# A change to a kernel

A Trainium2 kernel in Tile for eight cores. Each change is traced through the code before it is run; then its result is given, and at the end why.

## The inputs

From the reference program:

~~~python
D_MODEL = 1024
BATCH = 1
SEQ = 1024
DEPTH = 1
D_MIX = D_MODEL
D_CONV = D_MIX // 2
CONV_GROUPS = 8
D_GLA = D_MIX - D_CONV
GLA_HEADS = 4
HEAD_V = D_GLA // GLA_HEADS
HEAD_K = HEAD_V // 2
D_GLA_K = GLA_HEADS * HEAD_K
GATE_RANK = 16
GATE_NORMALIZER = 16.0
CHUNK = 64
D_FF = 2816
CONV_WIDTH = 3
EPS = 1e-6
SPLIT_SIZES = (D_CONV, D_CONV, D_CONV,
               D_GLA_K, D_GLA_K, D_GLA, D_GLA,
               GATE_RANK, GATE_RANK)
D_IN = sum(SPLIT_SIZES)
kernel_name = "hybrid_shortconv_gla_convffn_encoder"
_drawn_inputs = setup_float32
def setup_float32(seed: int = 0) -> dict:
    key = jax.random.key(0)
    ks = jax.random.split(key, 20)
    f32 = jnp.float32
    nrm = lambda k, shape, scale: jax.random.normal(k, shape, f32) * scale
    gain = lambda k, shape: 1.0 + 0.05 * jax.random.normal(k, shape, f32)
    return {
        "x": jax.random.normal(ks[0], (BATCH, SEQ, D_MODEL), f32),
        "norm_mix_pre": gain(ks[1], (DEPTH, D_MODEL)),
        "norm_mix_post": gain(ks[2], (DEPTH, D_MODEL)),
        "norm_ffn_pre": gain(ks[3], (DEPTH, D_MODEL)),
        "norm_ffn_post": gain(ks[4], (DEPTH, D_MODEL)),
        "w_in": nrm(ks[5], (DEPTH, D_MODEL, D_IN), D_MODEL ** -0.5),
        "conv_a": nrm(ks[6], (DEPTH, CONV_WIDTH, D_CONV), CONV_WIDTH ** -0.5),
        "gate_up_fwd": nrm(ks[7], (DEPTH, GATE_RANK, D_GLA_K), GATE_RANK ** -0.5),
        "gate_bias_fwd": nrm(ks[8], (DEPTH, D_GLA_K), 0.1),
        "gate_up_bwd": nrm(ks[9], (DEPTH, GATE_RANK, D_GLA_K), GATE_RANK ** -0.5),
        "gate_bias_bwd": nrm(ks[10], (DEPTH, D_GLA_K), 0.1),
        "gla_head_norm": gain(ks[11], (DEPTH, HEAD_V)),
        "w_out": nrm(ks[12], (DEPTH, D_MIX, D_MODEL), D_MIX ** -0.5),
        "w_up": nrm(ks[13], (DEPTH, D_MODEL, 2 * D_FF), D_MODEL ** -0.5),
        "conv_ffn": nrm(ks[14], (DEPTH, CONV_WIDTH, 2 * D_FF), CONV_WIDTH ** -0.5),
        "w_down": nrm(ks[15], (DEPTH, D_FF, D_MODEL), D_FF ** -0.5),
    }
def setup_float32(seed=0):
    import zlib
    import numpy as np
    out = dict(_drawn_inputs(seed))
    spreads = {}
    factors = {'gate_bias_fwd': 4.621, 'gate_bias_bwd': 4.306}
    for name, (base, spread) in spreads.items():
        noise = np.random.default_rng([zlib.crc32(name.encode()), seed]).standard_normal(out[name].shape)
        drawn = base * np.exp(spread * noise) if base else spread * noise
        out[name] = jnp.asarray(drawn.astype(out[name].dtype))
    for name, factor in factors.items():
        out[name] = (out[name] * factor).astype(out[name].dtype)
    return out
def setup_inputs():
    return {k: jnp.asarray(v).astype(jnp.bfloat16) for k, v in setup_float32(0).items()}
~~~

## The kernel

This version passes the check below. Parts that the changes do not touch are left out, as marked.

~~~python
import math
import concourse.bass as bass
from concourse import mybir
from concourse.libnrt import (
    TRN2_NUM_CORES_PER_NODE,
    PhysicalAddress,
    get_dma_mask_from_physical,
    logical_to_physical_core_id,
)
from concourse.kernels.custom_comms.operand import DstId, remote_transfer
BF = mybir.dt.bfloat16
F32 = mybir.dt.float32
ACT = mybir.ActivationFunctionType
OP = mybir.AluOpType
ET = mybir.EngineType
P = 128
T = 1024
D = 1024
KT = 8
DFF = 2816
HF = DFF // 2
NF = HF // P
EPS = 1e-6
OWN = 130
OWX = 132
def input_shard_spec():
    return {
        "gate_up_fwd": (None, None, ("core_a", "core_b")),
        "gate_up_bwd": (None, None, ("core_a", "core_b")),
        "gate_bias_fwd": (None, ("core_a", "core_b")),
        "gate_bias_bwd": (None, ("core_a", "core_b")),
    }
class Peers:
    def __init__(self, arm):
        self.r = arm.logical % 8
        self.base = arm.logical - self.r
        self.par = arm.node_id_4 & 1
        self.me = arm.pa.phys
    def phys(self, r):
        return logical_to_physical_core_id(self.base + r, self.par, trn_type="TRN2")
    def mask(self, r):
        return get_dma_mask_from_physical(self.me, self.phys(r))
    def mask_from(self, a, b):
        return get_dma_mask_from_physical(self.phys(a), self.phys(b))
    def send(self, r, mask, sem, src, dst):
        pa = PhysicalAddress.from_phys(self.phys(r))
        return remote_transfer(
            dst_ids=[DstId(rid=pa.rid, pnc=pa.pnc)],
            dma_engine_mask=mask,
            remote_sem=sem.sem,
            src=src,
            dst=dst,
        )
    def spread(self, n=2):
        taken, masks = 0, {}
        order = sorted(range(8), key=lambda d: bin(self.mask(d)).count("1"))
        for d in order:
            free = self.mask(d) & ~taken
            mine = [e for e in range(16) if free >> e & 1][:n]
            assert len(mine) == n
            masks[d] = sum(1 << e for e in mine)
            taken |= masks[d]
        return masks
def kernel(tc, ins, outs):
# ... lines 65 to 76 left out
    with contextlib.ExitStack() as st:
# ... lines 78 to 84 left out
        def ps(shape, dt=F32):
            return psum.tile(shape, dt, tag="ps", name="ps")
        mst = contextlib.ExitStack()
        mix = mst.enter_context(tc.sbuf_pool(name="mix", bufs=1))
        def after(inst, other):
            tc.add_manual_dep(
                inst.ins, other.ins.name,
                mybir.DependencyInfo(mybir.DependencyClass.Sync, mybir.DependencyReason.DATA),
                reason="bounded prefetch",
            )
        xts = []
        for i in range(8):
            if i == 4:
                xw = act.tile([P, D], BF, name="xw")
                nc.sync.dma_start(out=xw[:], in_=x[bass.ds(pid * P, P), :])
            xt = mix.tile([P, D], BF, tag="xt", bufs=8, name="xt")
            nc.sync.dma_start(out=xt[:], in_=x[i * P:(i + 1) * P, :])
            xts.append(xt)
        prowA = const.tile([10, P], BF, name="prowA")
        wr = mix.tile([P, KT, 224], BF, tag="wr", name="wr")
# ... lines 105 to 111 left out
        warm = mix.tile([P, D], BF, tag="junk", bufs=1, name="junk")
        nc.vector.memset(warm[:], 0.0)
        wps = ps([P, 512])
        for _ in range(10):
            nc.tensor.matmul(wps[:], warm[:, 0:P], warm[:, 0:512], start=True, stop=True)
        ident = const.tile([P, P], BF, name="ident")
        nc.gpsimd.memset(ident[:], 1.0)
# ... lines 119 to 122 left out
        prow = const.tile([96, P], BF, name="prow")
        gup = const.tile([32, P], BF, name="gup")
# ... lines 125 to 131 left out
        w2 = wts.tile([P, KT, 2048], BF, tag="wbig", name="w2")
# ... lines 133 to 145 left out
        gpost = const.tile([P, D], BF, name="gpost")
        nc.sync.dma_start(out=gpost[:], in_=ins["norm_ffn_post"][0:1, :].broadcast_to([P, D]))
        wo = wts.tile([P, KT, D], BF, tag="wmid", name="wo")
        wo_v = w_out.rearrange("(k p) c -> p k c", p=P)
# ... lines 150 to 152 left out
        wug = wts.tile([P, KT, HF], BF, name="wug")
        wuv = wts.tile([P, KT, HF], BF, name="wuv")
        w_up_k = w_up.rearrange("(k p) c -> p k c", p=P)
        def bounded(inst, n=3):
            after(inst, pieces[-n])
            pieces.append(inst)
        held = []
        for c0 in range(0, HF, 256):
            n = min(256, HF - c0)
            for wt, o0 in ((wug, 0), (wuv, DFF)):
                d_ = nc.sync.dma_start(out=wt[:, :, c0:c0 + n], in_=w_up_k[:, :, bass.ds(u * HF + (o0 + c0), n)])
                bounded(d_)
                if len(pieces) == 14:
                    held.append(d_)
        ones_d = const.tile([P, P], BF, name="ones_d")
        nc.vector.memset(ones_d[:], 1.0 / D)
        ones_e = const.tile([P, P], BF, name="ones_e")
        nc.vector.memset(ones_e[:], 1.0 / P)
        sgn = const.tile([P, 2], F32, name="sgn")
# ... lines 172 to 175 left out
        epsc = const.tile([P, 1], F32, name="epsc")
        nc.vector.memset(epsc[:], EPS)
        mhalf = const.tile([P, 1], F32, name="mhalf")
        nc.vector.memset(mhalf[:], -0.5)
        lnq = const.tile([P, 1], F32, name="lnq")
        nc.vector.memset(lnq[:], math.log(0.125))
        g_pre_t = const.tile([P, 8], F32, name="g_pre_t")
        g_pre = g_pre_t[:]
        pB = const.tile([P, 2], F32, name="pB")
        bias = pB[:, 0:1]
        hnorm = pB[:, 1:2]
        def gpre():
            ptp = ps([P, 8], BF)
            nc.tensor.transpose(ptp[:], prowA[0:8, :], ident[0:8, 0:8])
            nc.vector.tensor_copy(g_pre_t[:], ptp[:])
        def biases():
            ptb = ps([P, 10], BF)
            nc.tensor.transpose(ptb[:], prowA[:], ident[0:10, 0:10])
            nc.vector.tensor_copy(pB[:], ptb[:, 8:10])
        def rsqrt1(dst, src):
            nc.gpsimd.tensor_scalar(dst, src, EPS, 0.0, OP.add, OP.add)
            nc.gpsimd.tensor_tensor(dst, dst, mhalf[:], OP.pow)
        def rsqrt(dst, src, eps, tmp=None):
            t_ = dst if tmp is None else tmp
            nc.scalar.activation(t_, src, ACT.Ln, bias=epsc[:] if eps else 0.0)
            nc.scalar.activation(dst, t_, ACT.Exp, scale=-0.5)
        o_got = act.tile([P, 4, OWN], BF, name="o_got")
        h2 = act.tile([P, KT, OWN], BF, name="h2")
        g_got = act.tile([P, NF, P], BF, name="g_got")
# ... lines 205 to 209 left out
        def arms():
            return tc.SwitchCoreId([ET.Pool], n=TRN2_NUM_CORES_PER_NODE)
        wa = wts.tile([P, KT, 352], BF, name="wa")
        def wv():
            nc.vector.tensor_tensor(
                wa[:, :, 0:96], wr[:, :, 0:96], g_pre.unsqueeze(2).broadcast_to([P, KT, 96]), OP.mult)
        def wqk():
            for a in range(2):
                nc.gpsimd.tensor_tensor(
                    wa[:, :, 96 + 128 * a:224 + 128 * a].rearrange("p k (d f) -> p k d f", d=2),
                    wr[:, :, 96 + 64 * a:160 + 64 * a].unsqueeze(2).broadcast_to([P, KT, 2, 64]),
                    g_pre.unsqueeze(2).unsqueeze(3).broadcast_to([P, KT, 2, 64]), OP.mult)
        xT = act.tile([P, KT, T + 4], BF, tag="xT", name="xT")
        nc.vector.memset(xT[:, :, 0:2], 0.0)
        nc.vector.memset(xT[:, :, T + 2:T + 4], 0.0)
        ms = const.tile([P, 9], F32, name="ms")
        rs = const.tile([P, 9], F32, name="rs")
        vtok = mix.tile([P, 8, 64], BF, name="vtok")
        lrT = mix.tile([32, T + 1], BF, name="lrT")
        nc.vector.memset(lrT[:, 0:1], 0.0)
        X = mix.tile([P, T], F32, name="X")
        Xc = X[:].rearrange("p (c t) -> p c t", t=P)
        q_in = mix.tile([P, T], BF, name="q_in")
        k_in = mix.tile([P, T], BF, name="k_in")
        ktok = mix.tile([P, 8, P], BF, name="ktok")
        lnx = const.tile([P, 9], F32, name="lnx")
# ... lines 236 to 239 left out
        def stats(i, eng=nc.scalar):
            src = xts[i] if i < 8 else xw
            vec = eng is nc.vector
            junk = mix.tile([P, D], BF, tag="junkv" if vec and i < 8 else "junk", bufs=1, name="junk")
            if vec:
                nc.vector.scalar_tensor_tensor(junk[:], src[:], 1.0 / D, src[:], OP.mult, OP.mult, accum_out=ms[:, i:i + 1])
            else:
                nc.scalar.activation(junk[:], src[:], ACT.Square, scale=1.0 / 32, accum_out=ms[:, i:i + 1])
        def roots(i, n=1):
            rsqrt(rs[:, i:i + n], ms[:, i:i + n], EPS, tmp=lnx[:, i:i + n])
        def transp(i):
            xt = xts[i]
            tp = ps([P, KT, P], BF)
            for k in range(KT):
                nc.tensor.transpose(tp[:, k, :], xt[:, k * P:(k + 1) * P], ident[:])
            nc.vector.tensor_copy(xT[:, :, 2 + i * P:2 + (i + 1) * P], tp[:])
        def vlm(i):
            vl = ps([P, 96])
            for k in range(KT):
                nc.tensor.matmul(vl[:], xT[:, k, 2 + i * P:2 + (i + 1) * P], wa[:, k, 0:96], start=k == 0, stop=k == KT - 1)
            vls[i] = vl
        def lrt_(i):
            lrt = mix.tile([P, 32], BF, tag="lrt", bufs=3, name="lrt")
            nc.scalar.activation(lrt[:], vls[i][:, 64:96], ACT.Copy, scale=rs[:, i:i + 1])
            lrts[i] = lrt
        def vt(i):
            nc.vector.tensor_scalar(vtok[:, i, :], vls[i][:, 0:64], rs[:, i:i + 1], rs[:, i:i + 1], OP.mult, OP.mult)
        def lrm(i):
            hf = i // 4
            if i % 4 == 0:
                lrps[hf] = ps([32, 512], BF)
            nc.tensor.transpose(lrps[hf][:, (i % 4) * P:(i % 4 + 1) * P], lrts[i][:], ident[:])
            if i % 4 == 3:
                nc.scalar.copy(lrT[:, 1 + hf * 512:1 + (hf + 1) * 512], lrps[hf][:])
        def qkm(hf, a, k0, k1):
            if k0 == 0:
                qk[2 * hf + a] = ps([P, 512])
            for k in range(k0, k1):
                nc.tensor.matmul(
                    qk[2 * hf + a][:], wa[:, k, 96 + 128 * a:224 + 128 * a],
                    xT[:, k, 2 + hf * 512:2 + (hf + 1) * 512], start=k == 0, stop=k == KT - 1)
        pres = [None] * 2
        eqk = [None] * 2
        def prem(hf):
            pre = ps([P, 512])
            nc.tensor.matmul(pre[0:64, :], gup[:, 0:64], lrT[:, 1 + hf * 512:513 + hf * 512], start=True, stop=True)
            nc.tensor.matmul(pre[64:128, :], gup[:, 64:128], lrT[:, hf * 512:512 + hf * 512], start=True, stop=True)
            pres[hf] = pre
        abs_, mns = [None] * 2, [None] * 2
        def gate_act(hf):
            ab = mix.tile([P, 512], F32, tag="ab", bufs=2, name="ab")
            nc.scalar.activation(ab[:], pres[hf][:], ACT.Abs, bias=bias)
            nc.scalar.activation(ab[:], ab[:], ACT.Exp, scale=-1.0)
            nc.scalar.activation(ab[:], ab[:], ACT.Ln, bias=1.0)
            abs_[hf] = ab
        def gate_min(hf):
            mn = mix.tile([P, 512], F32, tag="mn", bufs=2, name="mn")
            nc.vector.tensor_scalar(mn[:], pres[hf][:], bias, 0.0, OP.add, OP.min)
            mns[hf] = mn
        def gate_scan(hf):
            sl = slice(hf * 512, (hf + 1) * 512)
            mn = mns[hf]
            nc.vector.tensor_tensor_scan(
                X[:, sl], mn[:], abs_[hf][:], 0.0 if hf == 0 else X[:, 511:512], OP.add, OP.subtract)
            dd = mn[:].rearrange("p (c t) -> p c t", t=P)
            nc.vector.tensor_tensor(
                dd, Xc[:, 4 * hf:4 * hf + 4, :],
                Xc[:, 4 * hf:4 * hf + 4, 64:65].broadcast_to([P, 4, P]), OP.subtract,
            )
        def gate_exp(hf):
            eq = mix.tile([P, 512], BF, tag="ee", bufs=3, name="eq")
            ek = mix.tile([P, 512], BF, tag="ee", bufs=3, name="ek")
            nc.scalar.activation(ek[:], mns[hf][:], ACT.Exp, scale=sgn[:, 1:2])
            nc.scalar.activation(eq[:], mns[hf][:], ACT.Exp, scale=sgn[:, 0:1], bias=lnq[:])
            eqk[hf] = (eq, ek)
        def kscaled(hf):
            sl = slice(hf * 512, (hf + 1) * 512)
            eq, ek = eqk[hf]
            nc.vector.tensor_tensor(k_in[:, sl], qk[2 * hf + 1][:], ek[:], OP.mult)
        def qscaled(hf):
            sl = slice(hf * 512, (hf + 1) * 512)
            eq, ek = eqk[hf]
            nc.vector.tensor_tensor(q_in[:, sl], qk[2 * hf][:], eq[:], OP.mult)
        def ktm(hf):
            kt = ps([P, 4, P], BF)
            for c in range(4):
                nc.tensor.transpose(kt[:, c, :], k_in[:, (4 * hf + c) * P:(4 * hf + c + 1) * P], ident[:])
            nc.scalar.copy(ktok[:, 4 * hf:4 * hf + 4, :], kt[:])
        am = mix.tile([P, 2, 8, P], BF, tag="wr", name="am")
        scs = {}
        def scm(hf, d):
            sc = ps([P, 4, P])
            for c in range(4):
                cs = slice((4 * hf + c) * P, (4 * hf + c + 1) * P)
                nc.tensor.matmul(sc[:, c, :], k_in[64 * d:64 * d + 64, cs], q_in[64 * d:64 * d + 64, cs], start=True, stop=True)
            scs[hf, d] = sc
        def amc(hf, d):
            dst = am[:, d, 4 * hf:4 * hf + 4, :]
            if d == 0:
                nc.scalar.copy(dst, scs[hf, d][:])
            else:
                nc.vector.tensor_copy(dst, scs[hf, d][:])
            sg = 1 if d == 0 else -1
            nc.gpsimd.affine_select(
                out=dst, in_=dst, pattern=[[0, 4], [sg, P]], compare_op=OP.is_ge,
                fill=0.0, base=0, channel_multiplier=-sg,
            )
        hO = act.tile([P, KT, OWX], BF, name="hO")
        xo = act.tile([P, KT, OWX], BF, name="xo")
        xwn = mix.tile([P, D], BF, tag="xt", bufs=8, name="xt")
        def own_scale():
            nc.vector.tensor_scalar(xwn[:], xw[:], rs[:, 8:9], 0.0, OP.mult, OP.add)
        def own_T():
            tp = ps([P, KT, P], BF)
            for k in range(KT):
                nc.tensor.transpose(tp[:, k, :], xwn[:, k * P:(k + 1) * P], ident[:])
            return tp
        def own_evac(tp):
            nc.vector.tensor_tensor(
                hO[:, :, 2:130], tp[:], g_pre.unsqueeze(2).broadcast_to([P, KT, P]), OP.mult)
        xh = const.tile([P, KT, 2, 2], BF, name="xh")
        sqh = const.tile([P, KT, 4], BF, name="sqh")
        Rh = const.tile([P, 4], F32, name="Rh")
        def halo():
            nc.gpsimd.tensor_copy(xh[:, :, 0, :], xT[:, :, bass.ds(pid * P, 2)])
            nc.gpsimd.tensor_copy(xh[:, :, 1, :], xT[:, :, bass.ds(pid * P + 130, 2)])
            xf = xh[:].rearrange("p k a b -> p k (a b)")
            nc.gpsimd.tensor_tensor(sqh[:], xf, xf, OP.mult)
            nc.gpsimd.tensor_tensor(xf, xf, g_pre.unsqueeze(2).broadcast_to([P, KT, 4]), OP.mult)
        def halo_root():
            mh = ps([P, 4])
            for k in range(KT):
                nc.tensor.matmul(mh[:], ones_d[:], sqh[:, k, :], start=k == 0, stop=k == KT - 1)
            rsqrt(Rh[:], mh[:], EPS)
        def halo_fin():
            nc.gpsimd.tensor_tensor(hO[:, :, 0:2], xh[:, :, 0, :], Rh[:, 0:2].unsqueeze(1).broadcast_to([P, KT, 2]), OP.mult)
            nc.gpsimd.tensor_tensor(hO[:, :, 130:132], xh[:, :, 1, :], Rh[:, 2:4].unsqueeze(1).broadcast_to([P, KT, 2]), OP.mult)
        arg = const.tile([P, 2, 8], F32, name="arg")
        fac = const.tile([P, 2, 8], F32, name="fac")
        dec = const.tile([P, 8], F32, name="dec")
        kvs = mix.tile([P, 8, 64], F32, tag="ab", bufs=2, name="ab")
        sp = mix.tile([P, 8, 64], BF, name="sp")
        osb = mix.tile([P, 8, OWN], BF, tag="junkv", bufs=1, name="junk")[0:64, :, :]
        def args():
            nc.gpsimd.tensor_tensor(arg[0:64, 0, 1:8], Xc[0:64, 1:8, 64], Xc[0:64, 0:7, 127], OP.subtract)
            nc.gpsimd.tensor_tensor(arg[64:128, 0, 0:7], Xc[64:128, 0:7, 64], Xc[64:128, 1:8, 0], OP.subtract)
            nc.gpsimd.tensor_tensor(arg[0:64, 1, :], Xc[0:64, :, 127], Xc[0:64, :, 64], OP.subtract)
            nc.gpsimd.tensor_tensor(arg[64:128, 1, ::-1], Xc[64:128, :, 0], Xc[64:128, :, 64], OP.subtract)
        def facs():
            nc.scalar.activation(fac[:], arg[:], ACT.Exp, scale=sgn[:, 0:1])
        def decs():
            nc.gpsimd.tensor_tensor(dec[0:64, :], fac[0:64, 0, :], fac[0:64, 1, :], OP.mult)
            nc.gpsimd.tensor_tensor(dec[64:128, :], fac[64:128, 0, ::-1], fac[64:128, 1, :], OP.mult)
        kvh = []
        def kvm(hf):
            if hf == 0:
                kvh.append(ps([P, 8, 64]))
            kv = kvh[0]
            for c in range(4 * hf, 4 * hf + 4):
                nc.tensor.matmul(kv[0:64, c, :], ktok[:, c, 0:64], vtok[:, c, :], start=True, stop=True)
                nc.tensor.matmul(kv[64:128, 7 - c, :], ktok[:, c, 64:128], vtok[:, c, :], start=True, stop=True)
        def states(fill):
            kv = kvh[0]
            nc.vector.tensor_tensor(kvs[:], kv[:], fac[:, 1, :].unsqueeze(2).broadcast_to([P, 8, 64]), OP.mult)
            for n in range(1, 7):
                nc.vector.scalar_tensor_tensor(kvs[:, n, :], kvs[:, n - 1, :], dec[:, n:n + 1], kvs[:, n, :], OP.mult, OP.add)
                if n < 5:
                    spc(n - 1)
                fill(2)
            nc.vector.tensor_tensor(
                sp[0:64, 5:8, :], kvs[0:64, 4:7, :], fac[0:64, 0, 5:8].unsqueeze(2).broadcast_to([64, 3, 64]), OP.mult)
            nc.vector.tensor_tensor(
                sp[64:128, 0:3, :], kvs[64:128, 6:3:-1, :], fac[64:128, 0, 0:3].unsqueeze(2).broadcast_to([64, 3, 64]), OP.mult)
        def spc(n):
            nc.scalar.mul(sp[0:64, n + 1, :], kvs[0:64, n, :], fac[0:64, 0, n + 1:n + 2])
            nc.scalar.mul(sp[64:128, 6 - n, :], kvs[64:128, n, :], fac[64:128, 0, 6 - n:7 - n])
        ops_ = [None] * 2
        def om(hf):
            op = ps([64, 4, P])
            for c in range(4):
                cc_ = 4 * hf + c
                nc.tensor.matmul(op[:, c, :], vtok[:, cc_, :], am[:, 0, cc_, :], start=c == 0, stop=False, skip_group_check=True)
                nc.tensor.matmul(op[:, c, :], vtok[:, cc_, :], am[:, 1, cc_, :], start=False, stop=False, skip_group_check=True)
            ops_[hf] = op
        def oi(hf):
            op = ops_[hf]
            for c in range(4):
                cc_ = 4 * hf + c
                cs = slice(cc_ * P, (cc_ + 1) * P)
                nc.tensor.matmul(op[:, c, :], sp[:, cc_, :], q_in[:, cs], start=False, stop=True, skip_group_check=True)
        def oc(hf):
            op, oth = ops_[hf], ops_[1 - hf]
            if hf == 0:
                cp = nc.scalar.copy
                cp(osb[0:64, 0:4, 1:129], op[:])
                cp(osb[0:64, 1:4, 0], op[:, 0:3, 127])
                cp(osb[0:64, 0:3, 129], op[:, 1:4, 0])
                cp(osb[0:64, 3, 129:130], oth[:, 0, 0:1])
            else:
                cp = nc.vector.tensor_copy
                cp(osb[0:64, 4:8, 1:129], op[:])
                cp(osb[0:64, 5:8, 0], op[:, 0:3, 127])
                cp(osb[0:64, 4:7, 129], op[:, 1:4, 0])
                cp(osb[0:64, 4, 0:1], oth[:, 3, 127:128])
        yT = act.tile([P, KT, OWN], BF, name="yT")
        cv = act.tile([P, 4, 3, OWX], BF, name="cv")
        mcv = act.tile([P, 4, OWX], BF, name="mcv")
        dg = act.tile([P, 3, 4, P], BF, name="dg")
        sgo = act.tile([P, 4, OWN], BF, name="sgo")
        pT = const.tile([P, 94], F32, name="pT")
        pgs = [None] * 2
        egs = [None] * 2
        def params():
            ptp2 = ps([P, 94], BF)
            nc.tensor.transpose(ptp2[:], prow[0:94, :], ident[0:94, 0:94])
            nc.vector.tensor_copy(pT[:], ptp2[:])
        def convm(j):
            pj = ps([P, 3, OWX])
            for a in range(3):
                c0 = 512 * a + j * P
                for k in range(KT):
                    nc.tensor.matmul(pj[:, a, :], w2[:, k, c0:c0 + P], hO[:, k, :], start=k == 0, stop=k == KT - 1)
            nc.scalar.copy(cv[:, j, :, :], pj[:])
            nc.gpsimd.tensor_tensor(mcv[:, j, :], cv[:, j, 0, :], cv[:, j, 1, :], OP.mult)
        def diag(j, n):
            for t in range(3):
                nc.gpsimd.tensor_tensor(
                    dg[:, t, j:j + n, :], ident[:].unsqueeze(1).broadcast_to([P, n, P]),
                    pT[:, 66 + 4 * t + j:66 + 4 * t + j + n].unsqueeze(2).broadcast_to([P, n, P]), OP.mult)
        def convt(j, n):
            yp = ps([P, n, OWN])
            for jj in range(n):
                for t in range(3):
                    nc.tensor.matmul(yp[:, jj, :], dg[:, t, j + jj, :], mcv[:, j + jj, t:t + OWN], start=t == 0, stop=t == 2)
            nc.vector.tensor_tensor(yT[:, j:j + n, :], yp[:], cv[:, j:j + n, 2, 1:131], OP.mult)
        def gom(j2):
            pg = ps([P, 2, OWN])
            for jj in range(2):
                c0 = 1536 + (2 * j2 + jj) * P
                for k in range(KT):
                    nc.tensor.matmul(pg[:, jj, :], w2[:, k, c0:c0 + P], hO[:, k, 1:131], start=k == 0, stop=k == KT - 1)
            pgs[j2] = pg
        def goa(j2):
            eg = work.tile([P, 2, OWN], F32, tag="eg", bufs=2, name="eg")
            nc.scalar.activation(eg[:], pgs[j2][:], ACT.Abs)
            nc.scalar.activation(eg[:], eg[:], ACT.Exp, scale=-1.0)
            nc.scalar.activation(eg[:], eg[:], ACT.Ln, bias=1.0)
            egs[j2] = eg
        def gob(j2):
            eg, pg = egs[j2], pgs[j2]
            nc.vector.scalar_tensor_tensor(eg[:], pg[:], 0.0, eg[:], OP.min, OP.subtract)
            nc.scalar.activation(eg[:], eg[:], ACT.Exp)
            nc.vector.scalar_tensor_tensor(sgo[:, 2 * j2:2 * j2 + 2, :], eg[:], hnorm, pg[:], OP.mult, OP.mult)
        def warmup(n):
            wt_ = ps([P, 512])
            for _ in range(n):
                nc.tensor.matmul(wt_[:], ident[:], wa[:].rearrange("p k c -> p (k c)")[:, 0:512], start=True, stop=True)
        V, A = nc.vector, nc.scalar
        with tc.manual_schedule(engines={ET.PE, ET.Activation, ET.DVE, ET.Pool}):
            transp(0)
            gpre()
            wv()
            stats(0)
            transp(1)
            stats(1, V)
            stats(2)
            vlm(0)
            transp(2)
            wqk()
            vlm(1)
            roots(0, 2)
            lrt_(0)
            lrt_(1)
            transp(3)
            stats(4)
            vt(0)
            vt(1)
            stats(3, V)
            vlm(2)
            lrm(0)
            transp(4)
            vlm(3)
            lrm(1)
            roots(2, 2)
            lrt_(2)
            lrt_(3)
            stats(6)
            transp(5)
            vt(2)
            vt(3)
            vlm(4)
            lrm(2)
            lrm(3)
            stats(5, V)
            transp(6)
            roots(4, 2)
            vlm(5)
            biases()
            prem(0)
            lrt_(4)
            stats(7)
            transp(7)
            lrt_(5)
            vt(4)
            vlm(6)
            vt(5)
            vlm(7)
# ... lines 547 to 579 left out
            args()
            nc.gpsimd.tensor_copy(xo[:], xT[:, :, bass.ds(pid * P, OWX)])
            sq = mix.tile([P, KT, OWX], BF, tag="junk", bufs=1, name="junk")
            kscaled(0)
            qscaled(0)
            gate_exp(1)
            facs()
            decs()
            warmup(3)
            ktm(0)
            scm(0, 0)
            scm(0, 1)
            amc(0, 0)
            kscaled(1)
            amc(0, 1)
            qscaled(1)
            own_evac(otp)
            nc.gpsimd.tensor_tensor(sq[:], xo[:], xo[:], OP.mult)
            kvm(0)
            ktm(1)
            scm(1, 0)
            scm(1, 1)
            kvm(1)
            amc(1, 0)
            amc(1, 1)
            convm(0)
            params()
            g_post, g_ffn = pT[:, 78:86], pT[:, 86:94]
            ones_x = const.tile([P, KT, P], BF, name="ones_x")
            ones_z = const.tile([P, KT, P], BF, name="ones_z")
            ms0 = const.tile([P, OWN], F32, name="ms0")
            emr = const.tile([P, OWN], BF, name="emr")
            gpf = const.tile([P, KT], F32, name="gpf")
            xog = act.tile([P, KT, OWN], BF, name="xog")
            side = []
            for m in range(KT):
                side.append((ones_x[:, m, :], ones_d[:], g_post[:, m:m + 1], 2.0))
                side.append((ones_z[:, m, :], ones_d[:], g_post[:, m:m + 1], g_post[:, m:m + 1]))
            def fill(n):
                for _ in range(min(n, len(side))):
                    dst, src, a, b = side.pop(0)
                    nc.vector.tensor_scalar(dst, src, a, b, OP.mult, OP.mult)
            states(fill)
            nc.gpsimd.tensor_tensor(gpf[:], g_post, g_ffn, OP.mult)
            diag(0, 2)
            convm(1)
            om(0)
            om(1)
            msp = ps([P, OWX])
            for k in range(KT):
                nc.tensor.matmul(msp[:], ones_d[:], sq[:, k, :], start=k == 0, stop=k == KT - 1)
            nc.scalar.copy(ms0[:], msp[:, 1:131])
            nc.gpsimd.tensor_scalar(ms0[:], ms0[:], EPS, 0.0, OP.add, OP.add)
            nc.gpsimd.tensor_scalar(emr[:], ms0[:], EPS, 0.0, OP.mult, OP.add)
            gom(0)
            goa(0)
            gom(1)
            diag(2, 2)
            oi(0)
            oi(1)
            oc(0)
            oc(1)
            goa(1)
            for arm in arms():
                pe = Peers(arm)
                masks = pe.spread()
                hh, uu = pe.r // 2, pe.r % 2
                cc.remote_dma_fused([
                    pe.send(d, masks[d], s_o, osb[0:64, d, :], o_got[64 * uu:64 * uu + 64, hh, :]) for d in range(8)
                ])
            convm(2)
            gob(0)
            convt(0, 2)
            convm(3)
            zps = [ps([P, 3, OWN]) for _ in range(3)]
            grp = ((0, 3), (3, 3), (6, 2))
            def zm(g, ks):
                g0, gn = grp[g]
                for m in range(gn):
                    for k in ks:
                        nc.tensor.matmul(
                            zps[g][:, m, :], wo[:, k, (g0 + m) * P:(g0 + m + 1) * P], yT[:, k, :],
                            start=m == 0 and k == 0, stop=k == KT - 1, skip_group_check=True)
            for g in range(3):
                zm(g, (0, 1))
            cc.wait_inc(s_o, 16, acquire=[o_got[:]])
            osq = act.tile([P, 4, OWN], BF, name="osq")
            og = act.tile([P, 4, OWN], BF, name="og")
            rh = act.tile([P, 4, OWN], BF, name="rh")
            osq_i = nc.vector.tensor_tensor(osq[:], o_got[:], o_got[:], OP.mult)
            after(held[0], osq_i)
            gob(1)
            convt(2, 1)
            pms = []
            for j2 in range(2):
                pm = ps([P, 2, OWN])
                for jj in range(2):
                    nc.tensor.matmul(pm[:, jj, :], ones_e[:], osq[:, 2 * j2 + jj, :], start=True, stop=False)
                    nc.tensor.matmul(pm[:, jj, :], ones_e[:], emr[:], start=False, stop=True)
                pms.append(pm)
            nc.vector.tensor_tensor(og[:], o_got[:], sgo[:], OP.mult)
            for j2 in range(2):
                lt = work.tile([P, 2, OWN], F32, tag="lt", name="lt")
                rsqrt(rh[:, 2 * j2:2 * j2 + 2, :], pms[j2][:], 0.0, tmp=lt[:])
            convt(3, 1)
            for g in range(3):
                zm(g, (2, 3))
            for j2 in range(2):
                nc.vector.tensor_tensor(
                    yT[:, 4 + 2 * j2:6 + 2 * j2, :], og[:, 2 * j2:2 * j2 + 2, :], rh[:, 2 * j2:2 * j2 + 2, :], OP.mult)
            for dst, src, a, b in side:
                nc.gpsimd.tensor_scalar(dst, src, a, b, OP.mult, OP.mult)
            side.clear()
            for m in range(KT):
                nc.gpsimd.tensor_scalar(xog[:, m, :], xo[:, m, 1:131], g_ffn[:, m:m + 1], 0.0, OP.mult, OP.add)
        mst.close()
        ffn = st.enter_context(tc.sbuf_pool(name="ffn", bufs=1, reuse_waits="tile"))
        zg = ffn.tile([P, KT, OWN], BF, name="zg")
        zf = ffn.tile([P, KT, OWN], BF, name="zf")
        zq = ffn.tile([P, KT, OWN], BF, name="zq")
        xz = ffn.tile([P, KT, OWN], BF, name="xz")
        with tc.manual_schedule(engines={ET.PE, ET.Activation, ET.DVE, ET.Pool}):
            def zfe(i):
                g0, gn = grp[i]
                gs = slice(g0, g0 + gn)
                nc.vector.tensor_tensor(zf[:, gs, :], zps[i][:, 0:gn, :], gpf[:, gs].unsqueeze(2).broadcast_to([P, gn, OWN]), OP.mult)
            s1, s2, s3 = ps([P, OWN]), ps([P, OWN]), ps([P, OWN])
            sums = {1: (s1, zq, lambda m: ones_d[:]), 2: (s2, xz, lambda m: ones_x[:, m, :]), 3: (s3, zq, lambda m: ones_z[:, m, :])}
            def sm(a, g):
                dst, src, w_ = sums[a]
                g0, gn = grp[g]
                for m in range(g0, g0 + gn):
                    nc.tensor.matmul(dst[:], w_(m), src[:, m, :], start=m == 0, stop=m == KT - 1)
            for g, (g0, gn) in enumerate(grp):
                zm(g, (4, 5, 6, 7))
                gs = slice(g0, g0 + gn)
                nc.scalar.activation(zq[:, gs, :], zps[g][:, 0:gn, :], ACT.Square)
                nc.vector.tensor_tensor(xz[:, gs, :], zps[g][:, 0:gn, :], xo[:, gs, 1:131], OP.mult)
                if g == 0:
                    for m in range(3):
                        nc.scalar.mul(zf[:, m, :], zps[0][:, m, :], gpf[:, m:m + 1])
                if g == 2:
                    zfe(1)
            for g in range(3):
                sm(1, g)
            for g in range(3):
                sm(3, g)
            for g in range(3):
                sm(2, g)
            dz = const.tile([P, OWN], F32, name="dz")
            dzb = const.tile([P, OWN], BF, name="dzb")
            lnz = const.tile([P, OWN], F32, name="lnz")
            rzb = const.tile([P, OWN], BF, name="rzb")
            s0 = const.tile([P, OWN], F32, name="s0")
            nc.scalar.activation(lnz[:], s1[:], ACT.Ln, bias=epsc[:])
            nc.scalar.activation(dz[:], lnz[:], ACT.Exp, scale=0.5)
            nc.scalar.activation(dzb[:], lnz[:], ACT.Exp, scale=0.5)
            nc.vector.scalar_tensor_tensor(s0[:], s1[:], EPS, ms0[:], OP.add, OP.mult)
            nc.vector.tensor_tensor(s0[:], s0[:], s3[:], OP.add)
            s4 = const.tile([P, OWN], F32, name="s4")
            xs = ffn.tile([P, KT, OWN], BF, name="xs")
            def zstep(eng, a, b, add):
                if add:
                    eng.tensor_tensor(zf[:, a:b, :], zf[:, a:b, :], xs[:, a:b, :], OP.add)
                else:
                    eng.tensor_tensor(xs[:, a:b, :], xog[:, a:b, :], dzb[:].unsqueeze(1).broadcast_to([P, b - a, OWN]), OP.mult)
            zstep(nc.gpsimd, 0, 3, False)
            zstep(nc.gpsimd, 0, 3, True)
            nc.vector.tensor_tensor(s4[:], s2[:], dz[:], OP.mult)
            nc.vector.tensor_tensor(s0[:], s0[:], s4[:], OP.add)
            rx = const.tile([P, OWN], BF, name="rx")
            lnr = const.tile([P, OWN], F32, name="lnr")
            rsqrt(rx[:], s0[:], 0.0, tmp=lnr[:])
            nc.scalar.activation(rzb[:], lnz[:], ACT.Exp, scale=-0.5)
            warmup(6)
            zfe(2)
            zstep(nc.vector, 3, 8, False)
            zstep(nc.vector, 3, 8, True)
            h2o = ffn.tile([P, KT, OWN], BF, name="h2o")
            for a in range(2):
                ks = slice(4 * a, 4 * a + 4)
                nc.vector.tensor_tensor(h2o[:, ks, :], zf[:, ks, :], rx[:].unsqueeze(1).broadcast_to([P, 4, OWN]), OP.mult)
            for g0, gn in grp:
                zp = zps[g0 // 3]
                for m in range(gn):
                    zg_last = nc.scalar.mul(zg[:, g0 + m, :], zp[:, m, :], g_post[:, g0 + m:g0 + m + 1])
            nc.scalar.preload_act_table_set("silu_and_others")
        x2 = ffn.tile([P, KT, P], BF, name="x2")
        for arm in arms():
            pe = Peers(arm)
            cc.remote_dma_fused([pe.send(pe.r ^ 1, pe.mask(pe.r ^ 1), s_h, h2o[:], h2[:])])
        cc.wait_inc(s_h, 16, acquire=[h2[:]])
        wda = wts.tile([P, 16, D], BF, tag="wbig", name="wda")
        wdb = wts.tile([P, 6, D], BF, tag="wmid", name="wdb")
        def wd(k):
            return wda[:, k, :] if k < 16 else wdb[:, k - 16, :]
        for k in range(2 * NF):
            first = u * HF + k * P if k < NF else HF - u * HF + (k - NF) * P
            d_ = nc.sync.dma_start(out=wd(k), in_=w_down[bass.ds(first, P), :])
            bounded(d_, 4)
            if k == 0:
                after(d_, zg_last)
        g_own = ffn.tile([P, NF, P], BF, name="g_own")
        g_oth = ffn.tile([P, NF, P], BF, name="g_oth")
        ups = {}
        def up_own(i, half):
            wt = (wug, wuv)[half]
            up = ps([P, 2, OWN])
            for k in range(KT):
                nc.tensor.matmul(up[:, 0, :], wt[:, k, i * P:(i + 1) * P], h2o[:, k, :], start=k == 0, stop=k == KT - 1, skip_group_check=True)
            ups[i, half] = up
        def up_peer(i, half):
            wt = (wug, wuv)[half]
            up = ups[i, half]
            for k in range(KT):
                nc.tensor.matmul(up[:, 1, :], wt[:, k, i * P:(i + 1) * P], h2[:, k, :], start=k == 0, stop=k == KT - 1, skip_group_check=True)
        for i in range(3):
            for half in range(2):
                up_own(i, half)
        for i in range(NF):
            us = []
            for half in range(2):
                if i >= 3:
                    up_own(i, half)
                up_peer(i, half)
                up = ups[i, half]
                b0 = 33 * half + i
                w = [pT[:, b0 + 11 * t:b0 + 11 * t + 1] for t in range(3)]
                cu = ffn.tile([P, 2, P], F32, tag="cu%d" % half, bufs=2, name="cu")
                nc.scalar.activation(cu[:], up[:, :, 1:129], ACT.Copy, scale=w[1])
                nc.vector.scalar_tensor_tensor(cu[:], up[:, :, 0:128], w[0], cu[:], OP.mult, OP.add)
                nc.vector.scalar_tensor_tensor(cu[:], up[:, :, 2:130], w[2], cu[:], OP.mult, OP.add)
                us.append(cu)
            sg_ = ffn.tile([P, 2, P], F32, tag="sg", bufs=2, name="sg")
            silu_last = nc.scalar.activation(sg_[:], us[0][:], ACT.Silu)
            pool_ = nc.vector if i == NF - 1 else nc.gpsimd
            g_last = pool_.tensor_tensor(g_oth[:, i, :], sg_[:, 1, :], us[1][:, 1, :], OP.mult)
            pool_.tensor_tensor(g_own[:, i, :], sg_[:, 0, :], us[1][:, 0, :], OP.mult)
            if i == 0:
                g_first = g_last
            if i in (3, 7, 10):
                a = {3: 0, 7: 4, 10: 8}[i]
                for arm in arms():
                    pe = Peers(arm)
                    cc.remote_dma_fused([
                        pe.send(pe.r ^ 1, pe.mask(pe.r ^ 1), s_g, g_oth[:, a:i + 1, :], g_got[:, a:i + 1, :])
                    ])
        cc.wait_inc(s_g, 48, acquire=[g_got[:]])
        x2t = ffn.tile([P, D], BF, name="x2t")
        x2_i = nc.gpsimd.tensor_tensor(x2[:], zg[:, :, 1:129], rzb[:, 1:129].unsqueeze(1).broadcast_to([P, KT, P]), OP.mult)
        after(x2_i, g_first)
        xp = ps([P, D], BF)
        for m in range(KT):
            nc.tensor.transpose(xp[:, m * P:(m + 1) * P], x2[:, m, :], ident[:])
        nc.vector.tensor_tensor(x2t[:], xp[:], xw[:], OP.add)
        cst.close()
        all_a = ffn.tile([P, 3, D], BF, name="all_a")
        all_b = ffn.tile([P, 4, D], BF, name="all_b")
# ... lines 838 to 844 left out
        m2 = const.tile([P, 4], F32, name="m2")
        r2 = const.tile([P, 2], F32, name="r2")
        yg = ffn.tile([P, D], BF, name="yg")
        fin = ffn.tile([P, D], BF, name="fin")
        for k0 in (0, NF):
            for hf in range(2):
                for k in range(k0, k0 + NF):
                    src = g_own[:, k, :] if k < NF else g_got[:, k - NF, :]
                    nc.tensor.matmul(y2[hf][:], src, wd(k)[:, hf * 512:(hf + 1) * 512], start=k == 0, stop=k == 2 * NF - 1)
        for i in range(2):
            junk = ffn.tile([P, 512], F32, tag="junk2", bufs=2, name="junk2")
            nc.scalar.activation(junk[:], y2[i][:], ACT.Square, scale=1.0 / 32, accum_out=m2[:, i:i + 1])
        nc.vector.tensor_tensor(yg[:, 0:512], y2[0][:], gpost[:, 0:512], OP.mult)
        nc.vector.tensor_tensor(m2[:, 3:4], m2[:, 0:1], m2[:, 1:2], OP.add)
        rsqrt(r2[:, 0:1], m2[:, 3:4], EPS, tmp=r2[:, 1:2])
        nc.vector.tensor_tensor(yg[:, 512:1024], y2[1][:], gpost[:, 512:1024], OP.mult)
        nc.scalar.mul(yg[:, 512:1024], yg[:, 512:1024], r2[:, 0:1])
        nc.vector.tensor_scalar(yg[:, 0:512], yg[:, 0:512], r2[:, 0:1], 0.0, OP.mult, OP.add)
        for hf in range(2):
            sl = slice(hf * 512, (hf + 1) * 512)
            nc.vector.tensor_tensor(fin[:, sl], yg[:, sl], x2t[:, sl], OP.add)
        for arm in arms():
            pe = Peers(arm)
# ... lines 868 to 885 left out
~~~

## The check

Each version is built for the chip and then run in the instruction-level simulator with its race detector on. The run must end, and the outputs must be finite and agree with the reference within bounds. A version can fail by a data race, a semaphore race, a deadlock, NaN or inf, wrong values, a read of memory that it has not written, or a refusal by the build. The simulator fills memory that was never written with NaN and refuses most reads of bytes that still belong to an earlier tile. Tile gives a tile its slot at its first write; tiles of one tag take their slots in the order in which the code first writes them, while other ready work may be reordered; a deadlock over slots is found when the kernel is built.

## Change 1, to the kernel above

~~~diff
--- before.py
+++ after.py
@@ -489,7 +489,8 @@
             eg, pg = egs[j2], pgs[j2]
             nc.vector.scalar_tensor_tensor(eg[:], pg[:], 0.0, eg[:], OP.min, OP.subtract)
             nc.scalar.activation(eg[:], eg[:], ACT.Exp)
-            nc.vector.scalar_tensor_tensor(sgo[:, 2 * j2:2 * j2 + 2, :], eg[:], hnorm, pg[:], OP.mult, OP.mult)
+        def goc(j2):
+            nc.vector.scalar_tensor_tensor(sgo[:, 2 * j2:2 * j2 + 2, :], egs[j2][:], hnorm, pgs[j2][:], OP.mult, OP.mult)
         def warmup(n):
             wt_ = ps([P, 512])
             for _ in range(n):
@@ -635,6 +636,14 @@
             goa(0)
             gom(1)
             diag(2, 2)
+            def sidep(n):
+                for _ in range(min(n, len(side))):
+                    dst, src, a, b = side.pop(0)
+                    nc.gpsimd.tensor_scalar(dst, src, a, b, OP.mult, OP.mult)
+            def xogp(a, b):
+                for m in range(a, b):
+                    nc.gpsimd.tensor_scalar(xog[:, m, :], xo[:, m, 1:131], g_ffn[:, m:m + 1], 0.0, OP.mult, OP.add)
+            sidep(2)
             oi(0)
             oi(1)
             oc(0)
@@ -647,10 +656,16 @@
                 cc.remote_dma_fused([
                     pe.send(d, masks[d], s_o, osb[0:64, d, :], o_got[64 * uu:64 * uu + 64, hh, :]) for d in range(8)
                 ])
+            xogp(0, 3)
+            gob(0)
+            gob(1)
+            goc(0)
+            goc(1)
             convm(2)
-            gob(0)
             convt(0, 2)
+            xogp(3, 5)
             convm(3)
+            convt(2, 1)
             zps = [ps([P, 3, OWN]) for _ in range(3)]
             grp = ((0, 3), (3, 3), (6, 2))
             def zm(g, ks):
@@ -660,16 +675,13 @@
                         nc.tensor.matmul(
                             zps[g][:, m, :], wo[:, k, (g0 + m) * P:(g0 + m + 1) * P], yT[:, k, :],
                             start=m == 0 and k == 0, stop=k == KT - 1, skip_group_check=True)
-            for g in range(3):
-                zm(g, (0, 1))
+            zm(0, (0, 1))
             cc.wait_inc(s_o, 16, acquire=[o_got[:]])
             osq = act.tile([P, 4, OWN], BF, name="osq")
             og = act.tile([P, 4, OWN], BF, name="og")
             rh = act.tile([P, 4, OWN], BF, name="rh")
             osq_i = nc.vector.tensor_tensor(osq[:], o_got[:], o_got[:], OP.mult)
             after(held[0], osq_i)
-            gob(1)
-            convt(2, 1)
             pms = []
             for j2 in range(2):
                 pm = ps([P, 2, OWN])
@@ -681,28 +693,25 @@
             for j2 in range(2):
                 lt = work.tile([P, 2, OWN], F32, tag="lt", name="lt")
                 rsqrt(rh[:, 2 * j2:2 * j2 + 2, :], pms[j2][:], 0.0, tmp=lt[:])
+            zm(1, (0, 1))
+            zm(2, (0, 1))
             convt(3, 1)
-            for g in range(3):
-                zm(g, (2, 3))
+            for k in (2, 3):
+                for g in range(3):
+                    zm(g, (k,))
             for j2 in range(2):
                 nc.vector.tensor_tensor(
                     yT[:, 4 + 2 * j2:6 + 2 * j2, :], og[:, 2 * j2:2 * j2 + 2, :], rh[:, 2 * j2:2 * j2 + 2, :], OP.mult)
-            for dst, src, a, b in side:
-                nc.gpsimd.tensor_scalar(dst, src, a, b, OP.mult, OP.mult)
-            side.clear()
-            for m in range(KT):
-                nc.gpsimd.tensor_scalar(xog[:, m, :], xo[:, m, 1:131], g_ffn[:, m:m + 1], 0.0, OP.mult, OP.add)
+            xogp(5, KT)
+            sidep(16)
         mst.close()
         ffn = st.enter_context(tc.sbuf_pool(name="ffn", bufs=1, reuse_waits="tile"))
         zg = ffn.tile([P, KT, OWN], BF, name="zg")
         zf = ffn.tile([P, KT, OWN], BF, name="zf")
         zq = ffn.tile([P, KT, OWN], BF, name="zq")
+        zb = ffn.tile([P, KT, OWN], BF, name="zb")
         xz = ffn.tile([P, KT, OWN], BF, name="xz")
         with tc.manual_schedule(engines={ET.PE, ET.Activation, ET.DVE, ET.Pool}):
-            def zfe(i):
-                g0, gn = grp[i]
-                gs = slice(g0, g0 + gn)
-                nc.vector.tensor_tensor(zf[:, gs, :], zps[i][:, 0:gn, :], gpf[:, gs].unsqueeze(2).broadcast_to([P, gn, OWN]), OP.mult)
             s1, s2, s3 = ps([P, OWN]), ps([P, OWN]), ps([P, OWN])
             sums = {1: (s1, zq, lambda m: ones_d[:]), 2: (s2, xz, lambda m: ones_x[:, m, :]), 3: (s3, zq, lambda m: ones_z[:, m, :])}
             def sm(a, g):
@@ -713,13 +722,10 @@
             for g, (g0, gn) in enumerate(grp):
                 zm(g, (4, 5, 6, 7))
                 gs = slice(g0, g0 + gn)
+                nc.scalar.copy(zb[:, gs, :], zps[g][:, 0:gn, :])
                 nc.scalar.activation(zq[:, gs, :], zps[g][:, 0:gn, :], ACT.Square)
-                nc.vector.tensor_tensor(xz[:, gs, :], zps[g][:, 0:gn, :], xo[:, gs, 1:131], OP.mult)
-                if g == 0:
-                    for m in range(3):
-                        nc.scalar.mul(zf[:, m, :], zps[0][:, m, :], gpf[:, m:m + 1])
-                if g == 2:
-                    zfe(1)
+                nc.vector.tensor_tensor(xz[:, gs, :], zb[:, gs, :], xo[:, gs, 1:131], OP.mult)
+                nc.gpsimd.tensor_tensor(zf[:, gs, :], zb[:, gs, :], gpf[:, gs].unsqueeze(2).broadcast_to([P, gn, OWN]), OP.mult)
             for g in range(3):
                 sm(1, g)
             for g in range(3):
@@ -743,8 +749,8 @@
                     eng.tensor_tensor(zf[:, a:b, :], zf[:, a:b, :], xs[:, a:b, :], OP.add)
                 else:
                     eng.tensor_tensor(xs[:, a:b, :], xog[:, a:b, :], dzb[:].unsqueeze(1).broadcast_to([P, b - a, OWN]), OP.mult)
-            zstep(nc.gpsimd, 0, 3, False)
-            zstep(nc.gpsimd, 0, 3, True)
+            zstep(nc.gpsimd, 0, 2, False)
+            zstep(nc.gpsimd, 0, 2, True)
             nc.vector.tensor_tensor(s4[:], s2[:], dz[:], OP.mult)
             nc.vector.tensor_tensor(s0[:], s0[:], s4[:], OP.add)
             rx = const.tile([P, OWN], BF, name="rx")
@@ -752,9 +758,8 @@
             rsqrt(rx[:], s0[:], 0.0, tmp=lnr[:])
             nc.scalar.activation(rzb[:], lnz[:], ACT.Exp, scale=-0.5)
             warmup(6)
-            zfe(2)
-            zstep(nc.vector, 3, 8, False)
-            zstep(nc.vector, 3, 8, True)
+            zstep(nc.vector, 2, 8, False)
+            zstep(nc.vector, 2, 8, True)
             h2o = ffn.tile([P, KT, OWN], BF, name="h2o")
             for a in range(2):
                 ks = slice(4 * a, 4 * a + 4)
@@ -762,7 +767,7 @@
             for g0, gn in grp:
                 zp = zps[g0 // 3]
                 for m in range(gn):
-                    zg_last = nc.scalar.mul(zg[:, g0 + m, :], zp[:, m, :], g_post[:, g0 + m:g0 + m + 1])
+                    zg_last = nc.scalar.mul(zg[:, g0 + m, :], zb[:, g0 + m, :], g_post[:, g0 + m:g0 + m + 1])
             nc.scalar.preload_act_table_set("silu_and_others")
         x2 = ffn.tile([P, KT, P], BF, name="x2")
         for arm in arms():
~~~

### Trace

1. The hunks, in order.
 - `gob` loses its `sgo` write, which moves to a new `goc(j2)` (eg, pg, hnorm, sgo).
 - `sidep` and `xogp` are defined on Pool. `sidep(2)` is placed before `oi(0)`.
 - After the `s_o` send come `xogp(0, 3)`, both `gob` and both `goc`. `convt(2, 1)` moves ahead of `zps`.
 - Only `zm(0, (0, 1))` stays before the `s_o` wait. Groups 1 and 2 start after the pms work, and k=2,3 becomes the outer loop.
 - The Pool tail becomes `xogp(5, KT)` and `sidep(16)`.
 - `zb` [P, 8, 130] BF is added to `ffn`. `zfe` is removed. ACT copies zps to zb, DVE forms xz from zb, and Pool forms zf from zb.
 - The `zstep` split moves from 3 to 2, and `zfe(2)` is dropped.
 - `zg` reads zb instead of zps.

2. Is `sgo` complete before `og`? `gob(0)` and `gob(1)` write egs[0] and egs[1], and `tag="eg", bufs=2` holds both. `goc(0)` writes sgo 0:2 and `goc(1)` writes 2:4. `nc.vector.tensor_tensor(og[:], o_got[:], sgo[:], OP.mult)` comes later on DVE, and the dependency is tracked. `goc` reads one PSUM tensor (pg), one SBUF tensor and a pointer scalar, within VectorE's one-PSUM-input limit.

3. Can the new order make a cycle? DVE runs stt0, stt1, goc0, goc1. ACT runs exp0 and exp1 before the `convm(2)` copy. stt1 needs `goa(1)`, which ACT has queued after `oc` and before exp0. exp0 needs only stt0, and goc0 needs exp0. Every edge points to an instruction earlier in the text, so there is no cycle.

4. Are all side entries made? There are 16. `states` calls `fill(2)` for n=1..6, so 12 are popped and four remain, for m=6 and 7. `sidep(2)` writes ones_x and ones_z for m=6. `sidep(16)` takes min(16, 2)=2, for m=7. The `sm` reads stand in the next block. `xogp` covers 0:3, 3:5 and 5:8, all eight, and xo and g_ffn were written earlier by the xT copy and `params`. The operands are in SBUF, so Pool may use them.

5. Does `convt(2, 1)` have its inputs? It reads mcv[2] and cv[2] from `convm(2)`, and dg[2] from `diag(2, 2)`, which is earlier on Pool. It writes yT[2]. `convt(3, 1)` follows `convm(3)` and precedes the k=3 reads. yT[0:2] come from `convt(0, 2)` before `zm(0, (0, 1))`.

6. Do the accumulation flags survive the k-outer order? Group g starts at m=0, k=0 with the bank's bits cleared. m=1, k=0 finds clear bits and overwrites. k=1 adds, then the k=2 pass over m and the k=3 pass add. No other start hits the bank before k=7. The tile is 3*130*4=1560 B, one bank. Group 2 has two m's and behaves the same. Starting groups 1 and 2 late changes nothing, because each still gets k=0 before k=2.

7. Do PSUM slots run out? The pool's count is left out. First writes on PE now go pj, yp, pj, yp, zps0, pm0, pm1, zps1, zps2, yp. At zps2 the long holders are three zps, plus pms awaiting ACT's Ln. pg0 and pg1 were freed by `goc`, and the ops banks by `oc`. The pms reads are written before `zm(1, ...)`, so a wait for a slot points backwards. Later there are three zps plus s1..s3 plus a warmup bank, seven at most, and the zps now end at the copy and Square. No slot cycle is visible.

8. Are zf and xz right? For g=0, zb[:, 0:3] is written by `nc.scalar.copy`, then xz and zf read that slice. For g=2 the slice is 6:8. zb is fully written before `zg`. zf is fully written on Pool. `zstep` 0:2 on Pool and 2:8 on DVE cover xs and zf once each, all before h2o. In forming zf from zb, Pool touches zb, gpf and zf only, none in PSUM. A bf16 rounding of z is added before inputs that were already stored as bf16, so the values should stay close. `zg_last` is still an instruction for `after(d_, zg_last)`.

9. The weight bound `after(held[0], osq_i)` holds back an up-weight piece. The matmuls before osq use w2, wo, ones and dg, not wug, so moving `convt(2, 1)` and the zm calls makes no new wait on a held DMA.

10. Does `zb` fit? Per partition, visible tiles are padded to 32 B.
 - wts: wbig 32768, wmid 16384, wug and wuv 45056, wa 5632, giving 99840.
 - act: xw 2048, o_got 1056, h2 2080, g_got 2816, xT 16448, hO 2112, xo 2112, yT 2080, cv 3168, mcv 1056, dg 3072, sgo 1056, xog 2080, and osq, og, rh 3168, giving 44352.
 - const: 3584 for prowA, ident, prow, gup, gpost, ones_d, ones_e; 384 for the small columns; 320 for xh through dec; pT 384; ones_x and ones_z 4096; ms0, emr, gpf 864; five fp32 rows 2720; three bf16 rows 864; m2 and r2 64. Total 13280.
 - work: eg 2112, lt at least 1056, giving 3168.
 The standing sum is 160640.

11. ffn before the change: zg, zf, zq, xz, xs, h2o 12480; x2 2048; g_own and g_oth 5632; cu 4096; sg 2048; x2t 2048; all_a and all_b 14336; yg and fin 4096; junk2 4096. That is 50880, for a total of 211520. With zb at 2080 the pool is 52960 and the total 213600.

12. The Trainium skill's SBUF page puts the usable size on trn2 near 208 KiB per partition, after the 16 KiB descriptor scratch. That is about 212992 B. The old total fits with 1472 B left, and the new one is 608 B over. `zb` shares no tag and frees nothing: zg, zf, zq and xz keep their own tags. Lines left out could only add tiles to these pools.

13. What could relieve it? `cst.close()` stands before all_a, and what cst holds is left out. All visible wts, act, const and ffn tiles stay needed or belong to pools still used after it (wd, g_got, m2), so none of these pools appears to be cst. Without the 32 B padding the sum is 212936, 56 B under, so the finding rests on the padding and on the pool sizes as read.

14. Weighing: order, coverage, flags and operand rules all close. The riskiest new access otherwise is `zb` feeding zf, xz and zg, closed by `nc.scalar.copy(zb[:, gs, :], ...)` ahead of each. The one open item is space, met at build before anything runs. The forecast is a refusal for lack of SBUF, with real doubt because the pool setup lines are not printed.

Verdict before the run: the build refuses it (chance of passing: 46 in 100).

### Result

The version was refused by the build.

~~~text
ValueError: Not enough space for pool "ffn" with 51.71875 kb per partition, max_allocated=0 in MemoryType.SB. There was 49.9375 kb per partition left
Pool allocated at kernel.py:811
~~~

## Trying a fix

Steps 10 to 12 found this fault. Step 11's 52960 B is the message's 51.71875 kb; 49.9375 kb, 51136 B, was left, so 1824 B are missing. `x2`, 2048 B, can take the slot of `xz`, whose readers finish before `x2` is written.

~~~diff
--- before.py
+++ after.py
@@ -711,5 +711,5 @@
         zq = ffn.tile([P, KT, OWN], BF, name="zq")
         zb = ffn.tile([P, KT, OWN], BF, name="zb")
-        xz = ffn.tile([P, KT, OWN], BF, name="xz")
+        xz = ffn.tile([P, KT, OWN], BF, tag="xz", name="xz")
         with tc.manual_schedule(engines={ET.PE, ET.Activation, ET.DVE, ET.Pool}):
             s1, s2, s3 = ps([P, OWN]), ps([P, OWN]), ps([P, OWN])
@@ -770,5 +770,5 @@
                     zg_last = nc.scalar.mul(zg[:, g0 + m, :], zb[:, g0 + m, :], g_post[:, g0 + m:g0 + m + 1])
             nc.scalar.preload_act_table_set("silu_and_others")
-        x2 = ffn.tile([P, KT, P], BF, name="x2")
+        x2 = ffn.tile([P, KT, P], BF, tag="xz", name="x2")
         for arm in arms():
             pe = Peers(arm)
~~~

The shared slot stays 2080 B, and `ffn` falls to 50912 B, leaving 224 B. The new wait holds the Pool write of `x2` behind the `sm(2, g)` matmuls. They are earlier and do not need `x2`, so no cycle forms. The remaining risk is the change's unrun part: PSUM slots, the new order and the bf16 rounding in `zb`. Each looks sound, so a pass is likely. Chance of passing: 88 in 100.

The patched version passed the check.

The pass confirms that the shared slot frees enough room and adds no cycle; the patched version was not run on a chip. The patch cures the fault and gives up no part of the change. It imposes no order that was not there: `s4`, `rx`, `h2o` and `after(x2_i, g_first)` already put the `x2` write behind the `xz` reads. `x2t` could share with `zq` instead, by the code; that was not run.

## Why change 1 failed

A pool must fit in what the pools still open leave; the message states this rule. Tiles of one tag share `bufs` slots sized to the largest tile, and a tag of its own costs a tile its full size. Before the change `ffn` fitted with 256 B over, so `zb`, a further tile of 2080 B, could not enter unless room was freed.

On a chip. The build refuses this version, so no program exists and nothing reaches a chip.

The trace in hindsight. Steps 10 to 12 decided it, and the cause is right. Step 11's `ffn` sum matches the message exactly. Step 12 is false twice: "fits with 1472 B left" should be 256 B, and "608 B over" should be 1824 B. The standing sum of 160640 B leaves 52352 B under the page's 212992 B. The message leaves 51136 B, so 1216 B went unseen. Likely they are in part a second `lt` buffer, as `work`'s default is unprinted; that buffer alone, at 1056 B, would not make up 1216 B. Step 13 is false: "the finding rests on the padding". The padding counted is 664 B, less than 1824 B. The result settles the doubt over space. The patched version keeps the reordering and passes, which bears out steps 3, 4, 6 and 8 in the simulator. The standing sum rested on unprinted pool setup.

To carry over. When a change adds a tile under its own tag to an SBUF pool that nearly fills the partition, add up that pool in bytes. Treat a standing sum taken from partly printed code as a lower bound on what is used.
